# A change to a kernel

A Trainium2 kernel in raw Bass. Each change is traced through the code before it is run; then its result is given, and at the end why.

## The inputs

From the reference program:

~~~python
D_MODEL = 2048
BATCH = 1
SEQ = 256
DEPTH = 2
GRID_W = 64
CTX_LEN = 256
N_MIXERS = 2
EPS = 1e-6
GLA_HEADS = 4
GLA_KEY_DIM = D_MODEL // 2
GLA_VAL_DIM = D_MODEL
GLA_DK = GLA_KEY_DIM // GLA_HEADS
GLA_DV = GLA_VAL_DIM // GLA_HEADS
GLA_GATE_RANK = 16
GLA_GATE_NORM = 16.0
GLA_CHUNK = 64
GLA_IN_DIM = 2 * GLA_KEY_DIM + 2 * GLA_VAL_DIM
DIFF_HEAD_DIM = 128
DIFF_HEADS = D_MODEL // (2 * DIFF_HEAD_DIM)
DIFF_VAL_DIM = 2 * DIFF_HEAD_DIM
DIFF_WIDTH = DIFF_HEADS * DIFF_VAL_DIM
DIFF_IN_DIM = 4 * DIFF_WIDTH
Q_BLOCK = 128
ROPE_BASE = 10000.0
kernel_name = "hybrid_gla_diffattn_prefix_dit"
_drawn_inputs = setup_inputs
def setup_inputs(seed: int = 0) -> dict:
    key = jax.random.key(seed)
    ks = jax.random.split(key, 24)
    n_a = (DEPTH + N_MIXERS - 1) // N_MIXERS
    n_b = DEPTH // N_MIXERS
    nrm = jax.random.normal
    f32 = jnp.float32
    D = D_MODEL
    return {
        "x": nrm(ks[0], (BATCH, SEQ, D), f32),
        "c": nrm(ks[1], (BATCH, D), f32),
        "ctx": nrm(ks[2], (BATCH, CTX_LEN, D), f32),
        "c_ctx": nrm(ks[3], (D,), f32),
        "norm_w": 1.0 + 0.02 * nrm(ks[4], (DEPTH, D), f32),
        "ada_w": nrm(ks[5], (DEPTH, D, 3 * D), f32) * D ** -0.5,
        "ada_b": 0.02 * nrm(ks[6], (DEPTH, 3 * D), f32),
        "gla_w_in": nrm(ks[7], (n_a, D, GLA_IN_DIM), f32) * D ** -0.5,
        "gla_gate_a1": nrm(ks[8], (n_a, 2, D, GLA_GATE_RANK), f32) * D ** -0.5,
        "gla_gate_a2": nrm(ks[9], (n_a, 2, GLA_GATE_RANK, GLA_KEY_DIM), f32) * GLA_GATE_RANK ** -0.5,
        "gla_gate_b": 0.1 * nrm(ks[10], (n_a, 2, GLA_KEY_DIM), f32),
        "gla_gn_w": 1.0 + 0.02 * nrm(ks[11], (n_a, GLA_DV), f32),
        "gla_w_out": nrm(ks[12], (n_a, GLA_VAL_DIM, D), f32) * GLA_VAL_DIM ** -0.5,
        "diff_w_in": nrm(ks[13], (n_b, D, DIFF_IN_DIM), f32) * D ** -0.5,
        "diff_qn_w": 1.0 + 0.02 * nrm(ks[14], (n_b, 2, DIFF_HEAD_DIM), f32),
        "diff_kn_w": 1.0 + 0.02 * nrm(ks[15], (n_b, 2, DIFF_HEAD_DIM), f32),
        "diff_lam": 0.1 * nrm(ks[16], (n_b, 4, DIFF_HEAD_DIM), f32),
        "diff_subln_w": 1.0 + 0.02 * nrm(ks[17], (n_b, DIFF_VAL_DIM), f32),
        "diff_w_out": nrm(ks[18], (n_b, DIFF_WIDTH, D), f32) * DIFF_WIDTH ** -0.5,
    }
def setup_inputs(seed=0):
    import zlib
    import numpy as np
    out = dict(_drawn_inputs(seed))
    spreads = {}
    factors = {'norm_w': 3.164,
     'gla_gn_w': 5.721,
     'diff_qn_w': 8.0,
     'diff_kn_w': 8.0,
     'diff_subln_w': 8.0}
    for name, (base, spread) in spreads.items():
        noise = np.random.default_rng([zlib.crc32(name.encode()), seed]).standard_normal(out[name].shape)
        drawn = base * np.exp(spread * noise) if base else spread * noise
        out[name] = __import__('jax').numpy.asarray(drawn.astype(out[name].dtype))
    for name, factor in factors.items():
        out[name] = (out[name] * factor).astype(out[name].dtype)
    return out
~~~

## The kernel

This version passes the check below. Parts that the changes do not touch are left out, as marked.

~~~python
import math
from contextlib import ExitStack
import numpy as np
import concourse.bass as bass
from concourse import mybir
F32 = mybir.dt.float32
F32R = mybir.dt.float32r
I32 = mybir.dt.int32
ACT = mybir.ActivationFunctionType
ALU = mybir.AluOpType
AX = mybir.AxisListType
P = 128
D = 2048
NT = 4
TOK = NT * P
X0, X1, C0, C1 = range(NT)
NK = D // P
CW = 512
PAIRS = NK // 2
RING = 4
# ... lines 21 to 23 left out
G_HEADS, G_DK, G_DV, G_RANK = 4, 256, 512, 16
G_NORM = 16.0
HALF = 64
A_HEADS, A_D, A_DV = 8, 128, 256
# ... lines 28 to 33 left out
HALF_COLS = D // 2
# ... lines 35 to 37 left out
def weigh_places():
    at_ = []
# ... lines 40 to 63 left out
def weigh_table():
    table = []
    for c, p, n in weigh_places():
        at_ = c * PAIRS + p
# ... lines 68 to 80 left out
GROUP = 2
# ... lines 82 to 121 left out
OUT1_BANKS = ((0, 1), (2, 3), (4, 7), (0, 1))
# ... lines 123 to 130 left out
class Steps:
    def __init__(self, eng, sem):
        self.eng, self.sem, self.n = eng, sem, 0
    def step(self, ins):
        ins.then_inc(self.sem, 1)
        self.n += 1
    def wait(self):
        self.eng.wait_ge(self.sem, self.n)
def build(nc, io, out):
    with ExitStack() as ctx:
        def sb(name, shape, dt=F32):
            return ctx.enter_context(nc.sbuf_tensor(name, shape, dt))
        def sem(name):
            return ctx.enter_context(nc.semaphore(name))
        hi = sb("acts_hi", [P, NK, TOK], F32R)
        lo_at = -(-nc.sbuf_base // 32) * 32
        lo = sb("acts_lo", [P, NK, TOK], F32R)
        w_hi = sb("w_hi", [P, RING, 2, CW], F32R)
        w_lo = sb("w_lo", [P, RING, 2, CW], F32R)
        a1 = sb("a1", [P, NK + 1, 2, 2, G_RANK], F32R)
        raw = sb("w_raw", [P, RING, 2, CW])
# ... lines 152 to 154 left out
        u = sb("u", [P, NT, D])
# ... lines 156 to 186 left out
        a1_raw = work[0:2 * NK, NT * D:NT * D + P * G_RANK].rearrange("e (p r) -> e p r", r=G_RANK)
# ... lines 188 to 214 left out
        v_hi = nc.alloc_sbuf_tensor_at("v_hi", [P, NT, D], F32R, offset=u_at)[:, :, 3 * CW:D]
# ... lines 216 to 223 left out
        yrow = view(6144, NT, CW)
# ... lines 225 to 237 left out
        q_t = view(9472, 2, 256)
        q_u = view(9984, 2, 256)
        o1 = q_t
# ... lines 241 to 245 left out
        gate1 = ada_w[:, 0].rearrange("p j n -> p (j n)")
        ada_acc = ada_w[:, 0].rearrange("p (m b) n -> p m (b n)", m=2)
        ada_tile = ada_w[:, 1].rearrange("p (i b) n -> p i (b n)", i=2)
        bank = [ctx.enter_context(nc.psum_tensor(f"bank{i}", [P, CW], F32)) for i in range(8)]
# ... lines 250 to 254 left out
        raw_in = [sem(f"raw_in{i}") for i in range(RING)]
# ... lines 256 to 277 left out
        acc_ok = sem("acc_ok")
        open_t, open_out = sem("open_t"), sem("open_out")
        freed = [sem(f"freed{i}") for i in range(NT)]
        sq_ok = sem("sq_ok")
        mean_ok = sem("mean_ok")
        rs_ok = sem("rs_ok")
        xn_ok = sem("xn_ok")
        xt_ok = sem("xt_ok")
# ... lines 286 to 291 stand in the diff
            return xT_dve, k + 1 - sum(i < k for i in ACT_TILES)
        a1_t = sem("a1_t")
        hf_ok = sem("hf_ok")
        zeros_ok = sem("zeros_ok")
        hi_ok = sem("hi_ok")
        acts_ok = sem("acts_ok")
# ... lines 298 to 310 left out
        gate_dram = nc.dram_tensor("gate_dram", (2, 2, D), F32, kind="Internal").ap()
        shift_dram = nc.dram_tensor("shift_dram", (2, D), F32, kind="Internal").ap()
# ... lines 313 to 318 left out
        q_ok = sem("q_ok")
# ... lines 320 to 325 left out
        at_t = sem("at_t")
        aT_hi_ok, v1_hi_ok = sem("aT_hi_ok"), sem("v1_hi_ok")
        aT_ok = sem("aT_ok")
        pv_ok = sem("pv_ok")
        ut0_t, uT0_ok = sem("ut0_t"), sem("uT0_ok")
        ut_t = sem("ut_t")
# ... lines 332 to 337 stand in the diff
        act_step = sem("act_step")
        block = ctx.enter_context(nc.Block())
        CONSTS = 3 * 16 + 2
        @block.sync
        def _(sp):
            sp.sem_inc(w_split, RING)
            sp.sem_inc(pair_done, RING)
            aw0 = io["ada_w"][0].rearrange("(k p) (s n) -> p k s n", p=P, n=D)
            def startup_quad(n):
                slot = startup_slot(n)
                if 5 <= n < 9:
                    sp.wait_ge(xt_ok, NK)
                elif 9 <= n < 11:
                    sp.wait_ge(ada_used, n - 8)
                elif n >= 11:
                    sp.wait_ge(ada_used, n - 5)
                g, i = n // PER_GROUP, n % PER_GROUP
                cols = slice(g * GROUP * P, (g + 1) * GROUP * P)
                quad = quad_slot[slot].rearrange("p j (a n) -> p (j a) n", n=GROUP * P)
                per = 8 // GROUP
                for k in range(per):
                    sp.dma_start(quad[:, 2 * k:2 * k + 2], aw0[:, per * i + k, 0:2, cols]).then_inc(ada_in[slot], 16)
            def modulation_tile(m):
                i, k = m // NK, m % NK
                layer, part = ((0, 2), (1, 0), (1, 1), (1, 2))[i // 2]
                if m < 2:
                    sp.wait_ge(ada_used, QUADS)
                else:
                    sp.wait_ge(weighed, m - 1)
                first = part * D + i % 2 * HALF_COLS
                sp.dma_start(ada_tile[:, m % 2], io["ada_w"][layer][k * P:(k + 1) * P, first:first + HALF_COLS])\
                    .then_inc(tile_in[m % 2], 16)
            sp.dma_start(ident[:], io["ident"]).then_inc(ident_in, 16)
            for t in range(NT):
                src = io["x"][0] if t < C0 else io["ctx"][0]
                sp.dma_start(u[:, t, :], src[(t % 2) * P:(t % 2 + 1) * P, :]).then_inc(x_in[t], 16)
                if t == 1:
# ... lines 375 to 378 left out
                    ):
                        sp.dma_start(dst, src).then_inc(vec_in, 16)
            def load_pair(c, p, parts):
                s = seq(c, p) % RING
                sp.wait_ge(w_split, seq(c, p) + 1)
                for dst, src in parts(p, raw[:, s]):
                    sp.dma_start(dst, src).then_inc(raw_in[s], 16)
            def side_by_side(w, first, second, width2=CW // 2):
                n = CW // 2
                def parts(p, slot):
                    return [(slot[:, :, n:n + width2], w[:, 2 * p:2 * p + 2, bass.ds(second, width2)]),
                            (slot[:, :, 0:n], w[:, 2 * p:2 * p + 2, bass.ds(first, n)])]
                return parts
            def one_range(w, first):
                def parts(p, slot):
                    return [(slot, w[:, 2 * p:2 * p + 2, bass.ds(first, CW)])]
                return parts
            def load_chunk(c, parts, following):
                for p in range(PAIRS):
                    if p < RING:
                        if c > 0:
                            load_pair(c, p + RING, parts)
                    elif following is not None:
                        load_pair(c + 1, p - RING, following)
# ... lines 403 to 415 left out
            def gla_head(h, following):
                if h > 0:
                    sp.wait_ge(logit_ok, h * 4)
                for row in range(0, P, G_RANK):
                    dr = row // (2 * G_RANK) % 2
                    sp.dma_start(a2[row:row + G_RANK],
# ... lines 422 to 429 left out
            def k_and_v(h):
                return side_by_side(wd, h * A_DV + D, h * A_DV + 2 * D)
            def attention_head(h, following):
                c = h * 2 + DIFF
                q_and_g = side_by_side(wd, h * A_DV, h * A_DV + 3 * D)
# ... lines 435 to 449 left out
            for h in range(0, A_HEADS - 1):
                attention_head(h, k_and_v(h + 1))
            def out1(i):
                def parts(p, slot):
                    j, kp = out1_pair(i * PAIRS + p)
                    return [(slot, w1[:, 2 * kp:2 * kp + 2, j * CW:(j + 1) * CW])]
                return parts
            attention_head(A_HEADS - 1, out1(0))
# ... lines 458 to 464 stand in the diff
            pool.memset(ones[:], 1.0).then_inc(const_in, 1)
            pool.memset(silu_p[:, :, 2:32], 0.0).then_inc(const_in, 1)
            for layer, cond in ((0, 0), (0, 1), (1, 0)):
                pool.dma_start(gate_dram[layer, cond:cond + 1], io["ada_b"][layer:layer + 1, 2 * D:3 * D])\
                    .then_inc(bias_in, 16)
            for cond in range(2):
                pool.dma_start(shift_dram[cond:cond + 1], io["ada_b"][1:2, 0:D]).then_inc(bias_in, 16)
            def fold_half(i):
                conds, half = 2 if i < 2 * GATE1 else 1, slice(i % 2 * HALF_COLS, (i % 2 + 1) * HALF_COLS)
# ... lines 474 to 479 left out
                for n, left in enumerate((64, 32, 16, 8, 4, 2)):
                    pool.dma_start(rows[0:left], rows[left:2 * left], accum_op=ALU.add,
# ... lines 482 to 487 left out
                for row in range(2):
                    pool.dma_start(total, rows[row], accum_op=ALU.add, max_dma_last_dim=4 * HALF_COLS).then_inc(fold, 16)
                    pool.wait_ge(fold, folded(i, 8 + row))
            pool.wait_ge(hf_ok, NK)
            pool.memset(d1m[:], 0.0).then_inc(zeros_ok, 1)
            pool.memset(d2m[:], 0.0).then_inc(zeros_ok, 1)
            pool.wait_ge(bias_in, 16 * 5)
# ... lines 495 to 500 stand in the diff
            def log_and_exp():
                act.preload_act_table_set("natural_log_exp_and_others")
            def split(c, p):
                s, w = seq(c, p) % RING, width(c)
                act.wait_ge(raw_in[s], landed(c, p))
                act.wait_ge(pair_done, seq(c, p) + 1)
                act.activation(w_hi[:, s, :, 0:w], raw[:, s, :, 0:w], ACT.Copy).then_inc(w_hi_ok, 1)
# ... lines 508 to 512 left out
            def rsqrt(n, width):
                act.wait_ge(mean_ok, n)
                st.step(act.activation(stat[:, 3, 0:width], stat[:, 1, 0:width], ACT.Ln))
                st.wait()
                act.activation(stat[:, 2, 0:width], stat[:, 3, 0:width], ACT.Exp, scale=-0.5).then_inc(rs_ok, 1)
            def row_squares(tiles):
                for t in tiles:
                    act.wait_ge(x_in[t], 16)
                    act.activation(hi[:, 4 * t:4 * t + 4, :].rearrange("p k n -> p (k n)"), u[:, t, :], ACT.Square,
# ... lines 522 to 533 left out
            act.dma_start(work[0:2 * NK, NT * D:NT * D + P * G_RANK],
# ... lines 535 to 547 left out
            def first_highs(g):
                for k in range(GROUP * g, GROUP * (g + 1)):
                    act.wait_ge(hf_ok, k + 1)
                    for m in range(2):
                        x = slice(m * 2 * P, (m + 1) * 2 * P)
                        last = act.activation(hi[:, k, x], xT[:, k, x], ACT.Identity, bias=mod[:, 0, k, m:m + 1])
# ... lines 554 to 583 left out
            def decays(h, n):
                b = bcum[:, n, :]
                act.wait_ge(d_ok, h * 4 + (n + 1))
                st.step(act.activation(k2, q2, ACT.Exp, scale=-1.0 / G_NORM))
# ... lines 588 to 594 left out
                st.wait()
# ... lines 596 to 601 left out
            def high_out0(p):
                for k in (2 * p, 2 * p + 1):
                    act.wait_ge(uT0_ok, k + 1)
                    act.wait_ge(pair_done, seq(OUT0 - 1, p) + (1 + RING))
                    act.activation(hi[:, k, :], uT0[:, k // 4, k % 4], ACT.Copy).then_inc(hi_ok, 1)
            def high_last(i):
                act.wait_ge(ut0_t, 12 + i + 1)
                act.activation(hi[:, 12 + i, :], bank[4 + i % 3][:], ACT.Copy,
                               scale=cols1[:, V_GN + i:V_GN + i + 1]).then_inc(hi_ok, 1)
            def gla_head(h, first):
                c = h * 3
                if not first:
                    splits(c, range(4, 8))
                splits(c + 1, range(0, 1))
                if first:
# ... lines 617 to 625 left out
                for n in range(4):
                    act.wait_ge(logit_out, h * 4 + (n + 1))
                    st.step(act.activation(ln_t[:, n], bcum[:, n], ACT.Abs))
                    st.wait()
                    st.step(act.activation(ln_t[:, n], ln_t[:, n], ACT.Exp, scale=-1.0))
                    st.wait()
# ... lines 632 to 638 left out
                for t in range(NT):
                    if t == NT - 1:
                        act.wait_ge(pair_done, seq(c + 1, PAIRS - 1) + (1 + RING))
                    else:
                        act.wait_ge(acc_ok, h * 9 + (3 + t + 1))
# ... lines 644 to 662 left out
                for t in range(NT):
                    if t == NT - 1:
                        act.wait_ge(pair_done, seq(c + 2, PAIRS - 1) + (1 + RING))
                    else:
                        act.wait_ge(acc_ok, c * 3 + (6 + t + 1))
# ... lines 668 to 679 left out
            def load_residual(j):
                act.wait_ge(acts_ok, NK + 12)
                cols = slice(j * CW, (j + 1) * CW)
                for t in range(NT):
                    src = io["x"][0] if t < C0 else io["ctx"][0]
                    act.dma_start(u[:, t, cols], src[(t % 2) * P:(t % 2 + 1) * P, cols]).then_inc(xres_in, 16)
# ... lines 686 to 690 left out
            def gate1_rows():
                act.wait_ge(fold, folded(2 * GATE1 + 1))
                act.dma_start(gate1, gate_dram[1, 0].partition_broadcast(P)).then_inc(gate1_in, 16)
# ... lines 694 to 714 left out
            def high1(m, k):
# ... lines 716 to 719 left out
                act.activation(hi[:, k, x], x1T[:, k, x], ACT.Identity, bias=mod[:, 2, k, m:m + 1]).then_inc(hi1_ok[m], 1)
# ... lines 721 to 785 left out
            def values_high(h):
                for i, t in enumerate(kv_order(h)):
                    if i == NT - 1:
                        act.wait_ge(pair_done, seq(h * 2 + DIFF, PAIRS - 1) + (1 + RING))
                    else:
                        act.wait_ge(acc_ok, h * 4 + 3 * DIFF + (i + 1))
                    act.activation(v1_hi[:, t], bank[t][:, A_DV:CW], ACT.Copy).then_inc(v1_hi_ok, 1)
            def high_out1(p):
                for k in (2 * p, 2 * p + 1):
                    if p < 7:
                        act.wait_ge(u1T_ok, p + 1)
                        act.wait_ge(pair_done, seq(OUT1 - 1, p) + (1 + RING))
                    else:
                        act.wait_ge(u1T_ok, A_HEADS)
                    act.activation(hi[:, k, 0:2 * P], uT1[:, k], ACT.Copy).then_inc(hi_ok, 1)
            def rope_rows():
                act.wait_ge(acts1_ok[1], NK)
                for i, name in enumerate(("cos", "sin", "cos", "sin")):
# ... lines 804 to 808 left out
            def attention_head(h, before):
# ... lines 810 to 830 left out
                if h == A_HEADS - 1:
# ... lines 832 to 844 left out
            for h in range(1, A_HEADS):
                attention_head(h, True)
                if h == A_HEADS - 1:
                    gate1_rows()
            for p in range(4, 7):
                split(OUT1, p)
                high_out1(p)
                if p == 4:
                    keys_high(A_HEADS - 1)
            queries_high(A_HEADS - 1)
            splits(OUT1, range(7, 8))
            splits(OUT1 + 1, range(0, 2))
            softmax(A_HEADS - 1, range(0, 2))
            splits(OUT1 + 1, range(2, 3))
            softmax(A_HEADS - 1, range(2, 4))
            splits(OUT1 + 1, range(3, 7))
            weights_high(A_HEADS - 1)
            splits(OUT1 + 1, range(7, 8))
            splits(OUT1 + 2, range(0, 1))
            rsqrt(A_HEADS * 3 + BATCH, 2)
# ... lines 865 to 867 left out
            def store(j):
                act.wait_ge(y_ok, j * 2 + 2)
                for t in range(2):
                    act.dma_start(out[0][t * P:(t + 1) * P, bass.ds(j * CW, CW)], yrow[:, 2 * (j % 2) + t]).then_inc(y_out[j % 2], 16)
            splits(OUT1 + 3, range(4))
            store(0)
            store(1)
# ... lines 875 to 883 stand in the diff
        @block.tensor
        def _(pe):
            def startup_quads(from_, to):
                per = 8 // GROUP
                for n in range(from_, to):
                    slot, g, i = startup_slot(n), n // PER_GROUP, n % PER_GROUP
# ... lines 890 to 925 left out
            def background(c, p):
                at_ = c * PAIRS + p
                for i in SUM_AT:
                    if SUM_AT[i] == at_:
                        half_sums(i)
            ALL = tuple((t, t) for t in range(NT))
            def project_pair(c, p, tiles, rows_stationary, frees=None, acts=None, halves=range(2), more=False, parts=()):
                s = seq(c, p) % RING
                pe.wait_ge(w_split, seq(c, p) + (1 + RING))
                for j in halves:
# ... lines 936 to 939 left out
                    k, wh, wl = 2 * p + j, w_hi[:, s, j], w_lo[:, s, j]
                    for t, b in tiles:
                        if k == 0 and frees is not None:
                            pe.wait_ge(freed[b], frees(b))
                        x = slice(t * P, (t + 1) * P)
                        if rows_stationary:
                            ops = ((hi[:, k, x], wl), (hi[:, k, x], wh), (lo[:, k, x], wh))
                        else:
                            ops = ((wl[:, x], hi[:, k, :]), (wh[:, x], hi[:, k, :]), (wh[:, x], lo[:, k, :]))
                        for i, (a, w) in enumerate(ops):
                            last = pe.matmul(bank[b][:], a, w, start=(k == 0 and i == 0),
                                             stop=(k == NK - 1 and i == 2))
                        if k == NK - 1 and (more or (t, b) != tiles[-1]):
                            last.then_inc(acc_ok, 2 if len(tiles) == 3 and t == 1 else 1)
# ... lines 954 to 993 left out
            def gate_columns(g):
# ... lines 995 to 998 left out
                for k in (2 * g, 2 * g + 1):
                    w = columns[:, k * 4 * G_RANK:k * 4 * G_RANK + P]
                    first = pe.matmul(bank[7][:], w, hi[:, k, :], start=(k == 0), stop=False)
                    last = pe.matmul(bank[7][:], w, lo[:, k, :], start=False, stop=(k == NK - 1))
                    if k % 2 == 0:
                        first.then_inc(pair_done, 1)
                if k == NK - 1:
                    last.then_inc(z_ok, 1)
            def later_keys(g, i):
# ... lines 1008 to 1015 left out
                b, x, s = bank[open_bank(g, i)], slice(i * P, (i + 1) * P), seq(OPEN, g) % RING
                pe.wait_ge(w_split, seq(OPEN, g) + (1 + RING))
                for j in range(2):
                    k, wh, wl = 2 * g + j, w_hi[:, s, j, x], w_lo[:, s, j, x]
                    pe.wait_ge(acts_ok, k + 1)
                    pe.matmul(b[:], wl, hi[:, k, :], start=(j == 0), stop=False)
                    pe.matmul(b[:], wh, hi[:, k, :], start=False, stop=False)
                    last = pe.matmul(b[:], wh, lo[:, k, :], start=False, stop=(j == 1))
# ... lines 1024 to 1073 left out
            def gate_logits(h):
# ... lines 1075 to 1080 left out
                for n in range(4):
                    first = 2 * G_RANK * (2 * (n % 2) + 1 - n // 2)
# ... lines 1083 to 1087 left out
            DIAG = {X0: (6, 0), X1: (6, 384), C0: (4, 256), C1: (5, 384)}
            def tok(v, t, n=P, at_=0):
                return v[:, t * P + at_:t * P + at_ + n]
            def unit_scores(h, n):
                pe.wait_ge(til_ok, h * 4 + (n + 1))
                back, first = n < 2, n == 0
# ... lines 1094 to 1101 left out
                for t in range(NT):
                    b, at_ = DIAG[t]
# ... lines 1104 to 1207 left out
            def last_out0():
                c = OUT0 + 3
                for p in range(RING):
# ... lines 1211 to 1214 left out
                for p in range(RING, PAIRS):
# ... lines 1216 to 1219 left out
                for p in range(RING, PAIRS):
# ... lines 1221 to 1228 left out
            def first_keys():
                def frees(b):
                    return kv_freed(0, b)
                for p in range(RING - 1):
# ... lines 1233 to 1238 left out
                for p in range(RING):
                    project_pair(DIFF, p, ALL[2:4], True, frees, parts=(1,))
                for p in range(RING, PAIRS):
# ... lines 1242 to 1250 left out
            def query_transposes(h):
                pe.wait_ge(q_ok, h + 1)
                for m in range(2):
                    for t in range(2):
                        last = pe.transpose(bank[6][:, (2 * m + t) * P:(2 * m + t + 1) * P],
                                            q_t[:, t, m * P:(m + 1) * P], ident[:])
# ... lines 1257 to 1266 left out
            def weight_transposes(h):
                pe.wait_ge(a_ok, h * 2 + 2)
                for b in range(2):
                    for kt in (2 * b, 2 * b + 1):
                        for t in range(2):
                            at_ = (kt % 2) * 256 + t * P
                            last = pe.transpose(bank[4 + b][:, at_:at_ + P], probs[:, t, 0, kt * P:(kt + 1) * P], ident[:])
                    last.then_inc(at_t, 1)
            def attention_outputs(h):
                pe.wait_ge(aT_ok, h * 2 + 2)
                for t in range(2):
                    for kt in range(NT):
                        o, x = bank[6][:, t * A_DV:(t + 1) * A_DV], slice(kt % 2 * 2 * P + t * P, kt % 2 * 2 * P + (t + 1) * P)
# ... lines 1280 to 1303 left out
            for h in range(1, A_HEADS):
                attention_head(h, {0: key_transposes, 1: query_transposes, 2: attention_scores,
                                   5: weight_transposes, 6: attention_outputs})
            def output_pair(s):
                j, kp = out1_pair(s)
                c, p = OUT1 + s // PAIRS, s % PAIRS
                pe.wait_ge(w_split, seq(c, p) + (1 + RING))
                for e in range(2):
                    k, wh, wl = 2 * kp + e, w_hi[:, p % RING, e], w_lo[:, p % RING, e]
                    if j < 2:
                        pe.wait_ge(acts_ok, 2 * NK + k + 1)
                    for t in range(2):
                        b = OUT1_BANKS[j][t]
                        if k == 0 and j != 2:
                            pe.wait_ge(freed[b], BANKS1 + j // 2)
                        x = slice(t * P, (t + 1) * P)
                        for i, (a, w) in enumerate(((hi[:, k, x], wl), (hi[:, k, x], wh), (lo[:, k, x], wh))):
                            last = pe.matmul(bank[b][:], a, w, start=(k == 0 and i == 0), stop=(k == NK - 1 and i == 2))
                        if k == NK - 1 and t == 0:
                            last.then_inc(acc_ok, 1)
                last.then_inc(pair_done, 1)
            def last_output_pair():
                s = 4 * PAIRS - 1
                j, kp = out1_pair(s)
                p = s % PAIRS
                pe.wait_ge(w_split, seq(CHUNKS - 1, p) + (1 + RING))
                for t in range(2):
                    x, out_ = slice(t * P, (t + 1) * P), bank[OUT1_BANKS[j][t]][:]
                    for e in range(2):
                        k, wh, wl = 2 * kp + e, w_hi[:, p % RING, e], w_lo[:, p % RING, e]
                        for i, (a, w) in enumerate(((hi[:, k, x], wl), (hi[:, k, x], wh), (lo[:, k, x], wh))):
                            last = pe.matmul(out_, a, w, start=False, stop=(e == 1 and i == 2))
                    last.then_inc(acc_ok if t == 0 else last_half, 1)
            behind_last = {1: key_transposes, 3: query_transposes, 5: attention_scores, 10: weight_transposes,
                           12: attention_outputs, 16: output_transposes}
            for s in range(4 * PAIRS - 1):
                output_pair(s)
                if s in behind_last:
                    behind_last[s](A_HEADS - 1)
            last_output_pair()
        @block.vector
        def _(dve):
            st = Steps(dve, dve_step)
            def complete(n, c, t, tiles=NT):
                if t == tiles - 1:
                    dve.wait_ge(pair_done, seq(c, PAIRS - 1) + (1 + RING))
                else:
                    dve.wait_ge(acc_ok, n + (3 if tiles == 3 and t == 1 else t + 1))
            def low(c, p):
                s, w = seq(c, p) % RING, width(c)
                dve.wait_ge(w_hi_ok, seq(c, p) + 1)
                dve.tensor_tensor(w_lo[:, s, :, 0:w], raw[:, s, :, 0:w], w_hi[:, s, :, 0:w].bitcast(F32), ALU.subtract)\
                    .then_inc(w_split, 1)
                at_ = c * PAIRS + p
                for m in range(WEIGHS):
                    if WEIGH_AT[m] == at_:
                        weigh(m)
            def weigh(m):
# ... lines 1362 to 1371 left out
                for cond in range(2 if i < 2 * GATE1 else 1):
# ... lines 1373 to 1375 left out
                    else:
                        last = dve.scalar_tensor_tensor(acc, ada_tile[:, m % 2], by, acc, ALU.mult, ALU.add)
                last.then_inc(weighed, 1)
            def add_last_half():
                dve.wait_ge(half_sum, 2)
                dve.wait_ge(half_out, 1)
                dve.tensor_tensor(ada_rows[:], ada_rows[:], bank[7][:], ALU.add).then_inc(half_out, 1)
# ... lines 1383 to 1385 left out
            def newton(width, done=None):
                v, r, s = (stat[:, i, 0:width] for i in (1, 2, 3))
                st.step(dve.tensor_tensor(s, r, r, ALU.mult))
                st.wait()
                st.step(dve.tensor_tensor(s, s, v, ALU.mult))
                st.wait()
                st.step(dve.tensor_scalar(s, s, -0.5, 1.5, ALU.mult, ALU.add))
                st.wait()
# ... lines 1394 to 1397 left out
                else:
                    st.step(refined)
                    st.wait()
            def mean_squares(width, count):
                dve.tensor_scalar(stat[:, 1, 0:width], stat[:, 0, 0:width], 1.0 / count, EPS, ALU.mult, ALU.add)\
# ... lines 1403 to 1414 left out
            st.step(dve.tensor_scalar(cols1[:, V_SUB:V_SUB + 2], cols1[:, V_SUB:V_SUB + 2], 1.0 - LAMBDA_INIT,
                                      None, ALU.mult))
            def take_group(g):
                dve.wait_ge(mod_sum, g + 1)
                tiles = slice(GROUP * g, GROUP * (g + 1))
                dve.tensor_tensor(mod[:, 0:2, tiles],
                                  bank[6][:, 0:4 * GROUP].rearrange("p (n s m) -> p s n m", s=2, m=2),
                                  cols2[:, 0:2 * NK].rearrange("p (s k) -> p s k", s=2)[:, :, tiles].unsqueeze(3)
                                  .broadcast_to([P, 2, GROUP, 2]), ALU.add).then_inc(ada_taken, 1)
            def take_columns(s):
                dve.wait_ge(mod_sum, STARTS + 1)
                dve.tensor_tensor(mod[:, s - 1].rearrange("p (j n) m -> p j n m", j=4),
                                  bank[7][:, 0:32].rearrange("p (n j m) -> p j n m", j=4, m=2),
                                  cols2[:, s * NK:(s + 1) * NK].rearrange("p (j n) -> p j n", j=4).unsqueeze(3)
                                  .broadcast_to([P, 4, 4, 2]), ALU.add).then_inc(ada_taken, 1)
            def scale_columns(layer, taken):
# ... lines 1431 to 1433 left out
                st.step(dve.scalar_tensor_tensor(s, s, 1.0, w, ALU.add, ALU.mult))
                st.wait()
# ... lines 1436 to 1439 left out
            def first_scaled(k):
                if k in ACT_TILES:
                    dve.wait_ge(*moved(k))
                for m in range(2):
                    x = slice(m * 2 * P, (m + 1) * 2 * P)
# ... lines 1445 to 1447 left out
            def first_remainder(k):
                dve.wait_ge(hi_ok, k + 1)
                for m in range(2):
                    x = slice(m * 2 * P, (m + 1) * 2 * P)
                    last = dve.scalar_tensor_tensor(lo[:, k, x], xT[:, k, x], mod[:, 0, k, m:m + 1],
                                                    hi[:, k, x].bitcast(F32), ALU.add, ALU.subtract)
                last.then_inc(acts_ok, 1)
            def scale_group(g):
# ... lines 1456 to 1460 left out
                st.step(dve.scalar_tensor_tensor(s, s, 1.0, w, ALU.add, ALU.mult))
                st.wait()
            def keys_partly(g, i):
# ... lines 1464 to 1467 left out
                else:
                    dve.wait_ge(open_out, OPEN_TILES * (g - 1) + i + 1)
                    last = dve.tensor_tensor(keys_kept[:, i] if g == STARTS - 1 else part[:, i], part[:, i], b[:],
                                             ALU.add)
# ... lines 1472 to 1489 left out
            st.wait()
# ... lines 1491 to 1518 left out
            def unit_tildes(h, n, between):
# ... lines 1520 to 1540 left out
                st.wait()
# ... lines 1542 to 1545 left out
                st.wait()
                dve.tensor_scalar(qA, qB, g_tot[:, between:between + 1], None, ALU.mult).then_inc(til_ok, 1)
            DIAG = {X0: (2, 0), X1: (2, 384), C0: (0, 256), C1: (1, 384)}
# ... lines 1549 to 1556 left out
            def low_last(i):
                dve.wait_ge(hi_ok, NK + 12 + i + 1)
                dve.scalar_tensor_tensor(lo[:, 12 + i, :], bank[4 + i % 3][:], cols1[:, V_GN + i:V_GN + i + 1],
                                         hi[:, 12 + i, :].bitcast(F32), ALU.mult, ALU.subtract).then_inc(acts_ok, 1)
            def gla_head(h, first):
# ... lines 1562 to 1582 left out
                for n in range(4):
# ... lines 1584 to 1586 left out
                    dve.tensor_scalar(bcum[:, n], bank[4 + n][:], bias, None, ALU.add).then_inc(logit_out, 1)
                for n in range(4):
                    dve.wait_ge(ln_ok, h * 4 + (n + 1))
                    st.step(dve.scalar_tensor_tensor(ln_t[:, n], bcum[:, n], 0.0, ln_t[:, n], ALU.min, ALU.subtract))
                    st.wait()
# ... lines 1592 to 1599 left out
                st.wait()
# ... lines 1601 to 1636 left out
                st.wait()
# ... lines 1638 to 1661 left out
            def after_layer0(j):
# ... lines 1663 to 1671 left out
                for t in range(NT):
                    x1 = u[:, t, bass.ds(j * CW, CW)]
                    dve.wait_ge(freed[t], c + 1)
                    dve.tensor_tensor(x1, y_part[:, t], x1, ALU.add).then_inc(x1_ok, 1)
# ... lines 1676 to 1678 left out
            def last_tiles(m):
# ... lines 1680 to 1684 left out
                for t in (2 * m, 2 * m + 1):
# ... lines 1686 to 1688 left out
                    dve.tensor_tensor(x1, y, x1, ALU.add).then_inc(x1_ok, 1)
            def norm1(m):
                dve.wait_ge(sq_ok, NT + NT * G_HEADS + 3 * NT + 2 * m + 2)
                st.step(dve.tensor_reduce(stat[:, 0, 0:2], x1_sq[:, 2 * m:2 * m + 2], AX.X, ALU.add))
                st.wait()
                inverse_rms(G_HEADS + 2 + m, 2, D)
                dve.tensor_tensor(diag1[:, 2 * m:2 * m + 2], ident[:].unsqueeze(1).broadcast_to([P, 2, P]),
                                  stat[:, 2, 0:2].unsqueeze(2).broadcast_to([P, 2, P]), ALU.mult).then_inc(rs1_diag, 1)
            def scaled1(m, k):
                if k % 2 == 0 or k < 12:
                    dve.wait_ge(x1T_ok, k + 1 if k < 12 else 12 + 2 * m + (k - 12) // 2 + 1)
                x = slice(m * 2 * P, (m + 1) * 2 * P)
                dve.scalar_tensor_tensor(x1T[:, k, x], x1T[:, k, x], mod[:, 3, k, m:m + 1], bank[ROW[m]][:, 0:2 * P],
                                         ALU.mult, ALU.mult).then_inc(x1s_ok[m], 1)
            def remainder1(m, k):
                dve.wait_ge(hi1_ok[m], k + 1)
                x = slice(m * 2 * P, (m + 1) * 2 * P)
                dve.scalar_tensor_tensor(lo[:, k, x], x1T[:, k, x], mod[:, 2, k, m:m + 1],
                                         hi[:, k, x].bitcast(F32), ALU.add, ALU.subtract).then_inc(acts1_ok[m], 1)
# ... lines 1708 to 1759 left out
            def rotate(n, tmp, i, normed_into, between):
                a, b = tmp
                dve.tensor_tensor(a, n, rope[:, i], ALU.mult)
                st.step(swapped(b, n, rope[:, i + 1]))
                lows(*between)
                st.wait()
                return dve.tensor_tensor(normed_into, a, b, ALU.add)
            def squares(dst, src, groups):
                st.step(dve.tensor_tensor(dst, src, src, ALU.mult))
                st.wait()
                st.step(dve.tensor_reduce(stat[:, 0, 0:groups],
                                          flat(dst).rearrange("p (g d) -> p g d", g=groups), AX.X, ALU.add))
                st.wait()
            BATCH = G_HEADS + 3
            def keys(h):
                c = h * 2 + DIFF
                for i, t in enumerate(kv_order(h)):
# ... lines 1777 to 1790 left out
                st.step(last)
                low(c + 1, 5)
                st.wait()
# ... lines 1794 to 1796 left out
                rotate(k_n[:, 0:2], (k_t[:, 0:2], k_t[:, 2:4]), 2, k_n[:, 0:2], (c + 1, range(6, 8)))\
# ... lines 1798 to 1804 left out
            def low_out1(p):
                for k in (2 * p, 2 * p + 1):
                    dve.wait_ge(hi_ok, 2 * NK + k + 1)
                    dve.tensor_tensor(lo[:, k, 0:2 * P], uT1[:, k], hi[:, k, 0:2 * P].bitcast(F32), ALU.subtract)\
                        .then_inc(acts_ok, 1)
            def queries(h):
# ... lines 1811 to 1813 left out
                if h == A_HEADS - 1:
# ... lines 1815 to 1820 left out
                if h == A_HEADS - 1:
# ... lines 1822 to 1826 left out
                dve.wait_ge(freed[b], qg_freed(h) + 1)
                q_raw = qg[:, :, 0:256]
                squares(q_t, q_raw, 4)
                inverse_rms(h * 3 + (BATCH + 2), 4, A_D)
                rs = stat[:, 2, 0:4].rearrange("p (t m) -> p t m", m=2)
                for m in range(2):
# ... lines 1833 to 1840 stand in the diff
                    dve.tensor_tensor(kT_lo[:, m], bank[4 + m][:], kT_hi[:, m].bitcast(F32), ALU.subtract)\
                        .then_inc(kT_ok, 1)
            def queries_out(h):
                dve.wait_ge(qT_hi_ok, h + 1)
                dve.tensor_tensor(qT_lo[:].rearrange("p m n -> p (m n)"), bank[6][:],
                                  qT_hi[:].bitcast(F32).rearrange("p m n -> p (m n)"), ALU.subtract).then_inc(qT_ok, 1)
            def maxima(h):
                for i in range(4):
                    dve.wait_ge(s_ok, h * 4 + (i + 1))
                    st.step(dve.tensor_reduce(smx[:, 3, i:i + 1], bank[4 + i][:], AX.X, ALU.max))
                    st.wait()
                    dve.tensor_scalar(smx[:, 0, i:i + 1], smx[:, 3, i:i + 1], -(A_D ** -0.5), None, ALU.mult)\
                        .then_inc(max_ok, 1)
            def weights(h, t):
                s0, s1 = smx[:, 2, 2 * t:2 * t + 1], smx[:, 2, 2 * t + 1:2 * t + 2]
                dve.wait_ge(p_ok, h * 4 + (2 * t + 2))
                st.step(dve.reciprocal(smx[:, 2, 2 * t:2 * t + 2], smx[:, 1, 2 * t:2 * t + 2]))
                st.wait()
                st.step(dve.tensor_tensor(s1, s1, lam[:, 3:4], ALU.mult))
                st.wait()
                st.step(dve.tensor_scalar(probs[:, t, 1], probs[:, t, 1], s1, None, ALU.mult))
                st.wait()
# ... lines 1863 to 1869 left out
            def gated(h):
                dve.wait_ge(pv_ok, h + 1)
                st.step(dve.tensor_copy(flat(o1), bank[6][:]))
                st.wait()
                squares(q_u, o1, 2)
# ... lines 1875 to 1897 left out
            for h in range(1, A_HEADS):
# ... lines 1899 to 1901 left out
            last_head = A_HEADS - 1
# ... lines 1903 to 1928 left out
            def result(j):
                if j >= 2:
                    dve.wait_ge(y_out[j % 2], 32)
                for t in range(2):
                    y, b = yrow[:, 2 * (j % 2) + t], OUT1_BANKS[j][t]
                    if t == 0:
                        dve.wait_ge(acc_ok, j + (3 * DIFF + 4 * A_HEADS + 1))
                    else:
                        dve.wait_ge(pair_done, seq(OUT1, OUT1_DONE[j]) + RING)
                    gated_y = dve.tensor_tensor(y, bank[b][:], gate1[:, j * CW:(j + 1) * CW], ALU.mult)
                    if j == 2:
                        st.step(gated_y)
                        st.wait()
                    else:
                        gated_y.then_inc(freed[b], 1)
                        dve.wait_ge(freed[b], BANKS1 + j // 2 + 1)
                    dve.tensor_tensor(y, y, u[:, t, j * CW:(j + 1) * CW], ALU.add).then_inc(y_ok, 1)
# ... lines 1946 to 1949 left out
            result(1)
            low(OUT1 + 3, 2)
            result(2)
            lows(OUT1 + 3, range(3, 8))
            def last_result():
# ... lines 1955 to 1968 stand in the diff
          "diff_subln_w", "diff_w_out")
def constants():
    n = 2 * P
    row = np.repeat(np.arange(n // GRID_W), GRID_W).astype(np.float32)
    col = np.tile(np.arange(GRID_W), n // GRID_W).astype(np.float32)
# ... lines 1974 to 1991 left out
def kernel(**inputs):
# ... lines 1993 to 2000 left out
    out = nc.dram_tensor("result", (1, 2 * P, D), F32, kind="ExternalOutput").ap()
    build(nc, io, out)
    return run_bass_kernel_spmd(nc, [arrays], core_ids=[0]).results[0]["result"]
~~~

## The check

Each version is built for the chip and then run in the instruction-level simulator with its race detector on. The run must end, and the outputs must be finite and agree with the reference within bounds. A version can fail by a data race, a semaphore race, a deadlock, NaN or inf, wrong values, a read of memory that it has not written, or a refusal by the build. The simulator fills memory that was never written with NaN and refuses most reads of bytes that still belong to an earlier tile.

## Change 1, to the kernel above

~~~diff
--- before.py
+++ after.py
@@ -286,6 +286,10 @@
         xT_dve, xT_act = sem("xT_dve"), sem("xT_act")
         ident_in = sem("ident_in")
         rs_diag, rs_row_t, rs_out = sem("rs_diag"), sem("rs_row_t"), sem("rs_out")
+        LAST_PARTS = ((0, 0, CW), (1, 0, CW // 2), (1, CW // 2, CW // 2))
+        def last_part(n):
+            t, first, cols = LAST_PARTS[n]
+            return yrow[:, 2 + t, first:first + cols], slice(3 * CW + first, 3 * CW + first + cols)
         def moved(k):
             if k in ACT_TILES:
                 return xT_act, ACT_TILES.index(k) + 1
@@ -332,6 +336,7 @@
         u1T_ok = sem("u1T_ok")
         lam_t, lam_pr_ok, lam_e, lam_ok = sem("lam_t"), sem("lam_pr_ok"), sem("lam_e"), sem("lam_ok")
         y_ok = sem("y_ok")
+        last_gated, y_last_ok = sem("last_gated"), sem("y_last_ok")
         y_out = [sem(f"y_out{i}") for i in range(2)]
         last_half = sem("last_half")
         dve_step = sem("dve_step")
@@ -458,7 +463,7 @@
             for i in range(3):
                 load_chunk(i + OUT1, out1(i), out1(i + 1))
             load_chunk(CHUNKS - 1, out1(3), None)
-            sp.wait_ge(y_ok, 3 * 2 + 2)
+            sp.wait_ge(y_last_ok, 2)
             sp.dma_start(out[0][P:2 * P, 3 * CW:7 * CW // 2], yrow[:, 3, 0:CW // 2]).then_inc(y_out[1], 16)
         @block.gpsimd
         def _(pool):
@@ -495,6 +500,10 @@
             for i in range(HALVES):
                 if i not in SUM_AT:
                     fold_half(i)
+            for n in range(2):
+                y, at_ = last_part(n)
+                pool.wait_ge(last_gated, n + 1)
+                pool.tensor_tensor(y, y, u[:, LAST_PARTS[n][0], at_], ALU.add).then_inc(y_last_ok, 1)
         @block.scalar
         def _(act):
             st = Steps(act, act_step)
@@ -875,9 +884,9 @@
             splits(OUT1 + 3, range(4, 6))
             store(2)
             splits(OUT1 + 3, range(6, 8))
+            act.wait_ge(y_last_ok, 1)
+            act.dma_start(out[0][0:P, 3 * CW:D], yrow[:, 2]).then_inc(y_out[1], 16)
             act.wait_ge(y_ok, 3 * 2 + 1)
-            act.dma_start(out[0][0:P, 3 * CW:D], yrow[:, 2]).then_inc(y_out[1], 16)
-            act.wait_ge(y_ok, 3 * 2 + 3)
             act.dma_start(out[0][P:2 * P, 7 * CW // 2:D], yrow[:, 3, CW // 2:CW]).then_inc(y_out[1], 16)
             for i in range(2):
                 act.wait_ge(y_out[i], 4 * 16 + 16 * i)
@@ -1833,8 +1842,10 @@
                     last = dve.tensor_tensor(q_raw[:, :, m * P:(m + 1) * P], q_raw[:, :, m * P:(m + 1) * P],
                                              rs[:, :, m:m + 1].broadcast_to([P, 2, P]), ALU.mult)
                 st.step(last)
+                if h == A_HEADS - 1:
+                    low(c + 1, 3)
                 st.wait()
-                rotate(q_raw, (q_t, q_u), 0, q_t, (c + 1, range(3, 4))).then_inc(q_ok, 1)
+                rotate(q_raw, (q_t, q_u), 0, q_t, (c + 1, range(3, 3 if h == A_HEADS - 1 else 4))).then_inc(q_ok, 1)
             def keys_out(h):
                 for m in range(2):
                     dve.wait_ge(kT_hi_ok, h * 2 + (m + 1))
@@ -1955,14 +1966,17 @@
                 j = 3
                 dve.wait_ge(y_out[j % 2], 32)
                 dve.wait_ge(acc_ok, j + (3 * DIFF + 4 * A_HEADS + 1))
-                for n, (t, first, cols) in enumerate(((0, 0, CW), (1, 0, CW // 2), (1, CW // 2, CW // 2))):
-                    y = yrow[:, 2 * (j % 2) + t, first:first + cols]
-                    at_ = slice(j * CW + first, j * CW + first + cols)
+                for n, (t, first, cols) in enumerate(LAST_PARTS):
+                    y, at_ = last_part(n)
                     if n == 1:
                         dve.wait_ge(last_half, 1)
-                    st.step(dve.tensor_tensor(y, bank[OUT1_BANKS[j][t]][:, first:first + cols], gate1[:, at_], ALU.mult))
-                    st.wait()
-                    dve.tensor_tensor(y, y, u[:, t, at_], ALU.add).then_inc(y_ok, 1)
+                    gated_y = dve.tensor_tensor(y, bank[OUT1_BANKS[j][t]][:, first:first + cols], gate1[:, at_], ALU.mult)
+                    if n < 2:
+                        gated_y.then_inc(last_gated, 1)
+                    else:
+                        st.step(gated_y)
+                        st.wait()
+                        dve.tensor_tensor(y, y, u[:, t, at_], ALU.add).then_inc(y_ok, 1)
             last_result()
 INPUTS = ("x", "c", "ctx", "c_ctx", "norm_w", "ada_w", "ada_b", "gla_w_in", "gla_gate_a1", "gla_gate_a2",
           "gla_gate_b", "gla_gn_w", "gla_w_out", "diff_w_in", "diff_qn_w", "diff_kn_w", "diff_lam",
~~~

### Trace

1. Hunks in order.
- Hunk 1: adds `LAST_PARTS` and `last_part(n)`, giving a view of `yrow[:, 2 + t]` and a column slice from `3 * CW`.
- Hunk 2: two new semaphores, `last_gated` and `y_last_ok`.
- Hunk 3: the sync store of `yrow[:, 3, 0:256]` waits on `y_last_ok >= 2` instead of `y_ok >= 8`.
- Hunk 4: GpSimd gains two `tensor_tensor` adds on `yrow` and `u`, waiting on `last_gated`, incrementing `y_last_ok`.
- Hunk 5: the scalar stores of `yrow[:, 2]` and `yrow[:, 3, 256:512]` wait on `y_last_ok >= 1` and `y_ok >= 7`.
- Hunk 6: for the last head, `low(c + 1, 3)` moves out of `rotate` to before `st.wait()`; touches `w_lo`, `raw`, `w_hi`, `w_split`, `dve_step`, `q_t`, `q_u`.
- Hunk 7: in `last_result`, parts 0 and 1 increment `last_gated` and lose their add; part 2 stays as it was. Banks 0 and 1.

2. `last_part` against the old indices, with j = 3: old `2 * (j % 2) + t` = 2 + t, old slice `j * CW + first`. n=0: `yrow[:, 2, 0:512]`, columns 1536:2048, t=0. n=1: `yrow[:, 3, 0:256]`, 1536:1792, t=1. n=2: `yrow[:, 3, 256:512]`, 1792:2048. These match the three stores: `out[0][0:P, 3 * CW:D]`, `out[0][P:2 * P, 3 * CW:7 * CW // 2]`, `out[0][P:2 * P, 7 * CW // 2:D]`. `yrow` is bound at line 224, before the helper is defined.

3. `y_ok` counts. `result(j)` increments once per t, so j = 0, 1, 2 give 6; `store(j)` waits for 2, 4, 6, unchanged. Old `last_result` added 7, 8, 9, agreeing with the old constants 7, 8, 9. Now only part 2 increments, so the total is 7, and `act.wait_ge(y_ok, 3 * 2 + 1)` is met by the add into `yrow[:, 3, 256:512]`, the bytes that store reads. All seven increments come from the vector engine. Whether lines left out hold another wait above 7 cannot be read; the printed waits are all reachable.

4. `last_gated`: increments at n=0 and n=1, attached to the vector multiplies; waits for 1 and 2 on GpSimd. Could 1 be met by the n=1 multiply? The Trainium skill, page "PSUM — Partial Sum Buffer", gives the vector and GpSimd queues as strict FIFO and says an increment attached to an engine instruction fires at its completion. One producer engine, the same counting form as `y_ok`. Value 1 means part 0, value 2 means both.

5. `y_last_ok`: two increments from GpSimd; scalar waits for 1, sync for 2. The Trainium skill, page "GPSIMD Engine Reference", warns that consecutive Pool instructions are no barrier between the eight cores, and says an instruction completes when all eight have finished. Each core runs add 0 before add 1, so add 1 cannot complete for all cores before add 0 has. The two adds touch `yrow[:, 2]` and `yrow[:, 3, 0:256]`, disjoint bytes, each on its own partitions, so no cross-core read arises.

6. Legality of the Pool adds. Operands are `yrow` (a view) and `u`, both fp32, equal shapes [128, 512] and [128, 256]. `u` is SBUF by `sb("u", ...)`; `yrow` is a DMA source, hence not PSUM. The bank read stays on the vector engine. The shared port pair only blocks one engine for an instruction; it gives no wrong data.

7. Is the Pool read of `u[:, t, 1536:2048]` ordered after its last writer? The printed writers are the adds into `x1` in `after_layer0` and `last_tiles`, on the vector engine before layer 1. They signal `x1_ok`, and `norm1` waits on `sq_ok`, the scalar squares of those rows; the scalar lines between are left out. The vector engine therefore passes those waits long before `last_result`, and `pool.wait_ge(last_gated, n + 1)` carries that order on. The read is under the name `u`, the same name and columns the old vector add used. `v_hi` aliases columns 1536:2048 of `u`, but `last_tiles` writes `x1` after layer 0 values are used. No later writer of `u` is printed after `last_gated`.

8. Earlier users of `yrow[:, 2:4]`: `store(1)` reads slots 2 and 3 with two DMAs on `y_out[1]`. `dve.wait_ge(y_out[j % 2], 32)` stands before the multiplies; the three later DMAs on `y_out[1]` can be issued only after `y_last_ok` or `y_ok >= 7`, both downstream of that wait. So 32 means `store(1)` alone, and Pool inherits it through `last_gated`. Final totals: `y_out[0]` 64, `y_out[1]` 32 + 48 = 80 = 4·16 + 16.

9. Removed waits in `last_result`: `st.wait()` after multiplies 0 and 1. Those guarded the add that followed, now guarded by `last_gated`. Vector neighbours: multiply 0 (bank 0, slot 2), wait `last_half`, multiply 1 (bank 1, 0:256), multiply 2 (bank 1, 256:512). Outputs are disjoint; inputs `gate1` and banks are read only. Multiply 0 follows `acc_ok`, incremented on the last matmul into bank 0, while TensorE writes bank 1; bank 1 is read after `last_half`. Multiply 2 and its add write 256:512 of slot 3 while Pool works on 0:256. `st.n` is a running count, so two fewer steps leave part 2's `st.wait()` exact.

10. Deadlock. Pool reaches its adds after the `fold_half` loop. `gate1_rows` waits on `fold`, and `result` reads `gate1`, so the last fold precedes the multiplies; no fold waits on `y_last_ok`. Nothing upstream of `last_gated` depends on the stores. Scalar passes `splits(OUT1 + 3, range(6, 8))` before waiting on `y_last_ok`, so TensorE can finish.

11. Hunk 6, last head h = 7. Old order: multiplies on `q_raw`, wait, the rotate multiplies, `low(c + 1, 3)`, wait, add. New order: multiplies, `low`, wait, rotate multiplies, empty `lows`, wait, add. `low` is called once either way, so `w_split` keeps its sequence. For h = 0 to 6 `range(3, 4)` is unchanged. Does rotate lose a guard? `st.wait()` before `rotate` still covers `q_raw`; inside, `st.step(swapped(...))` and `st.wait()` still stand before the add reading `a` and `b`. The unstepped write of `a` comes earlier on the same FIFO queue than the stepped one, and the `w_split` increment was never waited on by this engine, so it gave no cover. If `weigh` runs inside `low` and steps, `st.wait()` reads the updated `st.n`. The wait `w_hi_ok` now precedes only rotate's multiplies, which signal nothing but `dve_step`, and it already preceded `q_ok`; on the scalar side `split(OUT1, 4)` onwards and `queries_high` come after pair 3's split. `lows` is left out; an empty range gives it no pair. `w_lo` and `raw` do not overlap `q_raw` by name.

12. Weighing. The arithmetic is the same fp32 add on another engine; every count is reachable, and `y_ok`, `last_gated` and `y_last_ok` are single-sourced. The riskiest new access is the Pool read-modify-write of `yrow[:, 3, 0:256]` with its read of `u`, closed by `pool.wait_ge(last_gated, n + 1)` before and `sp.wait_ge(y_last_ok, 2)` after. The forecast is a pass, with a small residual chance of a race on `u` through lines left out.

Verdict before the run: it passes the check (chance of passing: 85 in 100).

### Result

The version passed the check. It also gave the right result on a Trainium2 chip.

## Why change 1 passed

A near version failed with a data race:

~~~text
PsumBankConflict: PSUM bank conflict (core 0): DVE READ(bank1) and the earlier PE WRITE(bank1) both use PSUM bank 1, partitions 0-31, and nothing orders them: the earlier instruction is PE instruction #7189 and engine DVE is only synchronized with PE instructions through #7186.
Prior Instruction I-11577 :  PE Matmult out=[dt.float32@bank1_set+256:[[512, 128], [1, 256]]] in=[dt.float32r@w_hi_set+3840:[[4096, 128], [1, 256]], dt.float32r@acts_lo_set+7808:[[8192, 128], [1, 128]]] start_tensor_calc=False stop_tensor_calc=True tile_size=(128, 128) tile_position=(0, 0)  update:S[last_half]++1
[cut]
~~~

From that version to this one:

~~~diff
--- before.py
+++ after.py
@@ -1337,12 +1337,11 @@
                 p = s % PAIRS
                 pe.wait_ge(w_split, seq(CHUNKS - 1, p) + (1 + RING))
-                for t, e, first, cols in ((0, 0, 0, CW), (0, 1, 0, CW), (1, 0, 0, CW),
-                                          (1, 1, 0, CW // 2), (1, 1, CW // 2, CW // 2)):
-                    x, n = slice(t * P, (t + 1) * P), slice(first, first + cols)
-                    k, wh, wl = 2 * kp + e, w_hi[:, p % RING, e, n], w_lo[:, p % RING, e, n]
-                    for i, (a, w) in enumerate(((hi[:, k, x], wl), (hi[:, k, x], wh), (lo[:, k, x], wh))):
-                        last = pe.matmul(bank[OUT1_BANKS[j][t]][:, n], a, w, start=False, stop=(e == 1 and i == 2 and first + cols == CW))
-                    if e == 1:
-                        last.then_inc(acc_ok if t == 0 else last_half, 1)
+                for t in range(2):
+                    x, out_ = slice(t * P, (t + 1) * P), bank[OUT1_BANKS[j][t]][:]
+                    for e in range(2):
+                        k, wh, wl = 2 * kp + e, w_hi[:, p % RING, e], w_lo[:, p % RING, e]
+                        for i, (a, w) in enumerate(((hi[:, k, x], wl), (hi[:, k, x], wh), (lo[:, k, x], wh))):
+                            last = pe.matmul(out_, a, w, start=False, stop=(e == 1 and i == 2))
+                    last.then_inc(acc_ok if t == 0 else last_half, 1)
             behind_last = {1: key_transposes, 3: query_transposes, 5: attention_scores, 10: weight_transposes,
                            12: attention_outputs, 16: output_transposes}
@@ -1970,6 +1969,6 @@
                 for n, (t, first, cols) in enumerate(LAST_PARTS):
                     y, at_ = last_part(n)
-                    if n > 0:
-                        dve.wait_ge(last_half, n)
+                    if n == 1:
+                        dve.wait_ge(last_half, 1)
                     gated_y = dve.tensor_tensor(y, bank[OUT1_BANKS[j][t]][:, first:first + cols], gate1[:, at_], ALU.mult)
                     if n < 2:
~~~

The tightest place is the vector read of bank 1 in `last_result`. Parts 1 and 2 read columns 0:256 and 256:512 of one bank. The message names the shared bank and partitions, and the Trainium skill, page "PSUM — Partial Sum Buffer", gives the rule: two engines on one bank and quadrant collide even at different columns, and matmuls complete in program order.

Here `last.then_inc(acc_ok if t == 0 else last_half, 1)` sits on the last of the six matmuls for t = 1. So `dve.wait_ge(last_half, 1)` means TensorE has finished with bank 1, and it stands ahead of both reads.

The near version split the last three matmuls of that group (e = 1) into column halves, incremented `last_half` after each half, and waited with `dve.wait_ge(last_half, n)`. Value 1 came after columns 0:256, with three matmuls into 256:512 still to run. The message fits: the vector engine is synchronized through #7186, and the write is #7189, three later. I-11577 writes `bank1_set+256`, 256 columns wide, and carries the second increment. The reader is not printed; it is likely the n = 1 multiply. That multiply stands in both versions, and here the single late increment protects it.

The new GpSimd adds touch only `yrow` and `u`. `pool.wait_ge(last_gated, n + 1)` orders them after the multiplies, and the `y_last_ok` waits order the stores after them.

The trace in hindsight. Step 9 decided it: "bank 1 is read after `last_half`". It did not state the bank rule, and step 12 ranked the Pool add as riskier than this read. Steps 3 to 5 and 8 recount correctly: 7, 2, 2, 64, 80.

Step 7 is false in "The printed writers are the adds into `x1`": two DMAs into `u` are also printed, `sp.dma_start(u[:, t, :], ...)` and the one in `load_residual`.

Step 10 is too broad in "Nothing upstream of `last_gated` depends on the stores": the multiplies stand behind `dve.wait_ge(y_out[j % 2], 32)`, which waits for `store(1)`. It holds for the three last stores, and `store(1)` needs only `y_ok` at 4, so no cycle arises.

Steps 3 (a further `y_ok` wait), 7, 10 (that `gate1_rows` follows the last fold) and 11 (`lows`, the split of pair 3) rested on left-out lines. The run settles those doubts for the simulator: no `y_ok` wait above 7 hangs, and no race on `u` was reported.

To carry over. When the last reads of a matmul result are split into column parts of one PSUM bank, check that the wait ahead of the first part counts the last matmul into that bank, not the last one into those columns.
